# A change to a kernel

A Trainium2 kernel in raw Bass. Each change is traced through the code before it is run; then its result is given, and at the end why.

## The inputs

From the reference program:

~~~python
D_MODEL = 1024
BATCH = 1
SEQ = 512
DEPTH = 1
DEC_BATCH = 1
DEC_SEQ = 64
PAST_LEN = 512
CHUNK = 64
SB_HEAD_DIM = 64
SB_HEADS = D_MODEL // 128
SB_WIDTH = SB_HEADS * SB_HEAD_DIM
SB_QBLOCK = 128
LRU_WIDTH = D_MODEL // 2
LRU_BLOCKS = 8
LRU_BLOCK_DIM = LRU_WIDTH // LRU_BLOCKS
LRU_C = 8.0
CONV_W = 4
SSM_INNER = D_MODEL // 2
SSM_HEAD_DIM = 64
SSM_HEADS = SSM_INNER // SSM_HEAD_DIM
SSM_GROUPS = 2
SSM_HPG = SSM_HEADS // SSM_GROUPS
SSM_STATE = 128
SSM_CONV_DIM = SSM_INNER + 2 * SSM_GROUPS * SSM_STATE
MIX_WIDTH = SB_WIDTH + LRU_WIDTH + SSM_INNER
N_BRANCH = 3
IN_SPLITS = (SB_WIDTH, 2 * SB_WIDTH, 3 * SB_WIDTH,
             3 * SB_WIDTH + LRU_WIDTH, 3 * SB_WIDTH + 2 * LRU_WIDTH,
             3 * SB_WIDTH + 2 * LRU_WIDTH + SSM_INNER,
             3 * SB_WIDTH + 2 * LRU_WIDTH + SSM_INNER + SSM_CONV_DIM)
IN_PROJ_WIDTH = IN_SPLITS[-1] + SSM_HEADS
N_EXPERT_GROUPS = 4
EXPERTS_PER_GROUP = 8
N_EXPERTS = N_EXPERT_GROUPS * EXPERTS_PER_GROUP
~~~

The reference program's inputs, by name, type and shape:

~~~text
x_prompt: float32 [1, 512, 1024]
x_sample: float32 [1, 64, 1024]
cache_sb_k: float32 [1, 1, 512, 8, 64]
cache_sb_v: float32 [1, 1, 512, 8, 64]
state_lru_conv: float32 [1, 1, 3, 512]
state_lru_h: float32 [1, 1, 512]
state_ssm_conv: float32 [1, 1, 3, 1024]
state_ssm_h: float32 [1, 1, 8, 64, 128]
g_mix: float32 [1, 1024]
w_in: float32 [1, 1024, 4104]
w_gate: float32 [1, 1024, 3072]
b_gate: float32 [1, 3072]
w_branch_out: float32 [1, 1536, 1024]
w_out: float32 [1, 1024, 1024]
lru_conv_w: float32 [1, 4, 512]
lru_conv_b: float32 [1, 512]
lru_w_a: float32 [1, 8, 64, 64]
lru_b_a: float32 [1, 512]
lru_w_x: float32 [1, 8, 64, 64]
lru_b_x: float32 [1, 512]
lru_lambda: float32 [1, 512]
ssm_conv_w: float32 [1, 4, 1024]
ssm_conv_b: float32 [1, 1024]
ssm_dt_bias: float32 [1, 8]
ssm_a_log: float32 [1, 8]
ssm_d: float32 [1, 8]
ssm_norm_g: float32 [1, 512]
g_ffn: float32 [1, 1024]
w_router_group: float32 [1, 1024, 4]
b_router_group: float32 [1, 4]
w_router_expert: float32 [1, 1024, 32]
b_router_expert: float32 [1, 32]
w_expert_gate: float32 [1, 32, 1024, 512]
w_expert_up: float32 [1, 32, 1024, 512]
w_expert_down: float32 [1, 32, 512, 1024]
g_final: float32 [1024]
~~~

## The kernel

This version passes the check below. Parts that the changes do not touch are left out, as marked.

~~~python
from contextlib import ExitStack
import concourse.bass as bass
from concourse import mybir
F32 = mybir.dt.float32
F32R = mybir.dt.float32r
I32 = mybir.dt.int32
U32 = mybir.dt.uint32
ALU = mybir.AluOpType
ACT = mybir.ActivationFunctionType
AXX = mybir.AxisListType.X
P = 128
D = 1024
# ... lines 13 to 16 left out
HALF = T // 2
KD = D // P
# ... lines 19 to 21 left out
HD = 64
PAIRS = HEADS // 2
KB = SEQ // P
# ... lines 25 to 33 left out
SAMP = SEQ + GAP
# ... lines 35 to 43 left out
DE = D // 2
# ... lines 45 to 69 left out
for _b in range(3):
    for _c in range(KD):
        UNITS += [("gate", _b * D + _c * P)]
# ... lines 73 to 78 left out
UIX = {u: i for i, u in enumerate(UNITS)}
# ... lines 80 to 96 left out
for _b in range(3):
    for _c in range(KD):
        for _h in range(2):
            ITEMS += [("g", _c, _h, UIX[("gate", _b * D + _c * P)], 0, _b),
# ... lines 101 to 106 left out
for _i, _it in enumerate(ITEMS):
    IDX[(_it[0],) + _it[1:3] + _it[5:]] = _i
FIRST_OF, LAST_OF = {}, {}
for _i, _it in enumerate(ITEMS):
# ... lines 111 to 116 left out
SLOT, BEFORE, ARRIVAL = {0: 0, 1: FIRST_SLOT, 2: FIRST_SLOT + 1}, {0: None, 1: None, 2: None}, {0: 1, 1: 1, 2: 1}
# ... lines 118 to 136 left out
SPLIT_AT = {u: FIRST_OF[u] - AHEAD for u, v in enumerate(UNITS) if u > 0 and (v[0] != "branch" or v[1] > 0)}
# ... lines 138 to 141 left out
SPLIT_NO = {u: NVP + n for n, u in enumerate(SPLITS)}
# ... lines 143 to 203 left out
for _i, _s in enumerate((26, 28)):
    job(MIX1 + _s, "mix_split", 1, _i)
for _t, _s in enumerate((34, 40, 48, 56, 63)):
# ... lines 207 to 240 left out
def trunk_and_experts(nc, a, o):
    ctx = ExitStack()
    with ctx:
        def sb(name, shape, dt=F32):
            return ctx.enter_context(nc.sbuf_tensor(name, shape, dt))
        def ps(name, shape):
            return ctx.enter_context(nc.psum_tensor(name, shape, F32))
# ... lines 248 to 302 left out
        def pair_r(s, part, k):
            v = ring_r if s < NSLOT else early_r
            s %= NSLOT
            return v[:, 2 * s + part:2 * s + part + 3:2, k, :]
# ... lines 307 to 331 left out
        first = region("first", cut[0], 2 * 2048, F32)
        first_r = region("first_r", cut[0], 2 * 2048).rearrange("p (s k n) -> p s k n", s=4, k=KD)
        for s in range(2):
            raw.append(first[:, 2048 * s:2048 * s + 1024].rearrange("p (k n) -> p k n", k=KD))
# ... lines 336 to 381 left out
        w_u = at(wexp_off + 8192, 2 * KD, DE)
        w_d = at(wexp_off + 16384, 2 * (DE // P), D)
# ... lines 384 to 414 left out
        rank, first, twice, place, col, side, is_over, div = (at(take(2 * NT), NT, 2) for _ in range(8))
# ... lines 416 to 422 left out
        xT = at(take(D), KD, P)
        hidT = at(take(DE), DE // P, P)
        gate_t = at(take(DE), DE)
        hid = at(take(DE), DE)
        y_off = take(D)
        w_g = [at(wexp_off, 2 * KD, DE), at(take(2 * KD * DE), 2 * KD, DE)]
        assert cut[0] <= front
        y_high = region("y_high", y_off, D)
        y_rest = region("y_rest", g_ffn_off, D)
        over_high = region("over_high", u2_off, D)
        over_rest = region("over_rest", u2_off + D, D)
        over_hot = region("over_hot", u2T_off + D, NT * P)
        over_place = at(merged_off + D, 2 * NT, P)
        over_col, over_weight = (at(merged_off + D + 2 * NT * (P + OPAIRS * i), 2 * NT, OPAIRS) for i in range(2))
        square = [at(wexp_off + 16384 + 512 * i, 512) for i in range(2 * NT)]
        cs = [small]
        def tiny(*dims):
            n = 1
            for d in dims:
                n *= d
            cs[0] += n
            assert cs[0] <= small + SMALL
            return at(cs[0] - n, *dims)
        w_dt_h = tiny(KD * 8)
        ssq = tiny(8)
        rstd = tiny(8)
        sp_x, sp_e, sp_u, sp_l, sp_m, sp_p = (tiny(44) for _ in range(6))
        dt_sb = sp_x[:, 0:40].rearrange("p (t h) -> p t h", t=NT)
        a_exp = tiny(8)
        dA = tiny(NT, 8)
        ls4 = tiny(WT)
        ls4n = tiny(WT)
        acs = tiny(8)
        ea = tiny(8)
        cd = tiny(8)
        ssy = tiny(2)
        rsy = tiny(2)
        ss2 = tiny(8)
        rs2 = tiny(8)
        w_r = tiny(KD, 36)
        w_dt_hr = region("w_dt_high_r", small, KD * 8).rearrange("p (k n) -> p k n", k=KD)
        w_dt_rr = region("w_dt_rest_r", w_dt_off, KD * 8).rearrange("p (k n) -> p k n", k=KD)
        w_sel = tiny(NT, 2)
        ss3 = tiny(2, NT)
        rs3 = tiny(8)
        rev = tiny(NE)
        iota_f = tiny(NE)
        tok_id = tiny(NT).bitcast(I32)
        iota_i = tiny(NE).bitcast(I32)
        tok_f = tiny(NT)
        tab = tiny(NPC).bitcast(I32)
        slot_tok = tiny(NPC)
        slot_weight = tiny(NPC)
        weight_now = tiny(1)
        idx_now = tiny(1).bitcast(I32)
        over_total = tiny(1).bitcast(I32)
        over_expert = tiny(OVB).bitcast(I32)
        assert cs[0] <= small + SMALL
        pj = ps("pj", [P, 2, 512])
        za = ps("za", [P, 2, 512])
        zb = ps("zb", [P, 2, 512])
        zz = [za, zb]
        oa = ps("oa", [P, 512])
        ms = ps("ms", [P, 512])
        def add_bank(k):
            return (pj, zb)[k % NBANK // 2][:, k % 2, :]
        u2d = nc.dram_tensor("u2d", (T, D), F32, kind="Internal").ap()
        names = """
            route_ps route_in routed mix_high mix_rest vp_in consts gmix_in ut_u ut_h high_r rest_r wdt_r
            gb_zero par_in bc_in kp_in par_up ssq_r var_r std_r xn_r pe_par xt_ps ut_r pj_full pj_act pj_dve
            kp_ps kp_r ko_ps ko_r dt_ps dt_raw dt_r z_r nab_r ln_e l_r sp_r zw_r s_sum w_r_ o_r o_out
            masked conv_c silu_t silu_r turn_ps turn_r lruw_in lruw_z lru_ps lru_tr lru_ac lru_gt lru_m2
            lru_mu lru_h ob_r hs_ps hs_r td_r dec_ps acs_r d_r ea_r em_r e_r m_r xdt_r xdd_r tz_r mix_ps
            hcd_r h_r y0_r y1_r y2_r yg_r ssy_r vy_r sy_r yn_r yt_ps oc_r so_ps so_r so_out v_out tl_out
            tl_ps tl_r gm_r gains_in u2_r u2t_ps u2t_r lg_ps lg_r ids_r fexp_in fexp_r idx_r idx_seen over_c xg_in
            xt2_ps xt2_a xt2_d wu_in wd_in gate_done up_done gate_th gate_mul hid_r hidt_ps hidt_r down_a
            down_b yh_r yl_r hot_r sc_ps sc_r over_ps over_r fin_r fin_out dve_c pool_c sp_dve sp_act lru_pool side_dma""".split()
        S = {n: sem(n) for n in names}
        x_in = [sem(f"x_in{t}") for t in range(NT)]
        wg_in = [sem(f"wg_in{s}") for s in range(2)]
# ... lines 503 to 508 stand in the diff
            e, v = DRAINED[n]
            return S["pj_act"] if e == 0 else S["pj_dve"], v
        def wait_drained(eng, n):
            s, v = drained(n)
            eng.wait_ge(s, v)
        def rows(ap, lo, n):
            return ap.rearrange("l (r p) -> (l r) p", p=P)[lo:lo + n, :]
        def att_view(buf, u):
            kind, hp, kb = ATT[u]
            if kind == "p":
                return buf[:, :, 0:SEQ - kb * P]
            return buf[0:P if kb < KB else DEC, :, 0:PAIRS * DEC]
        def mix_part(br, i):
            if br == 1:
                return slice(2 * i, 2 * i + 2), slice(0, T)
            return slice(0, WT), slice(TT[i][0], TT[i][0] + TT[i][1])
        def tw_cols(t):
            o0, n = TT[t]
            lo = o0 if t < NT - 1 else SAMP
            return lo, n
        block = ctx.enter_context(nc.Block())
        @block.sync
        def _(sp):
            def reload_x(t):
                o0, n = TT[t]
                src = a["x_prompt"][0, o0:o0 + n, :] if t < NT - 1 else a["x_sample"][0]
                sp.dma_start(h[0:n, t, :], src).then_inc(x_in[t], 16)
            for t, (o0, n) in enumerate(TT):
                src = a["x_prompt"][0, o0:o0 + n, :] if t < NT - 1 else a["x_sample"][0]
                sp.dma_start(x0[0:n, t, :], src).then_inc(x_in[t], 16)
                if t == 1:
                    for c in range(2):
                        sp.dma_start(v_raw[:, :, 256 * c:256 * (c + 1)],
                                     a["w_in"][0, :, 1024 + 256 * c:1280 + 256 * c].rearrange("(k p) n -> p k n", p=P)
                                     ).then_inc(unit_in[3 * c], 16)
            for u, unit in enumerate(UNITS):
                if u == 0:
                    continue
                if u == 3:
                    sp.wait_ge(unit_in[1], 16)
                    sp.wait_ge(unit_in[2], 16)
                    sp.dma_start(kp_raw, a["cache_sb_k"][0, 0].rearrange("(b p) h d -> p b (h d)", p=P)
                                 ).then_inc(S["kp_in"], 16)
                    sp.dma_start(vp_sb, a["cache_sb_v"][0, 0].rearrange("(b p) h d -> p b (h d)", p=P)
                                 ).then_inc(S["vp_in"], 16)
                if BEFORE[u] is not None:
                    sp.wait_ge(S["pj_full"], LAST_OF[BEFORE[u]] + 1)
                if u == OUT_EARLY:
                    sp.wait_ge(S["mix_rest"], 2 + NT)
                    sp.wait_ge(S["pj_full"], MIX1 + 8 * KD)
                    sp.wait_ge(S["so_out"], 32)
                    sp.wait_ge(S["tl_out"], 16 * 6)
                if u == OUTU + 2:
                    sp.wait_ge(S["pj_full"], IDX[("g", KD - 1, 1, 2)] + 1)
                    reload_x(0)
                if unit[0] == "branch":
                    src = a["w_branch_out"][0, unit[1] * W:(unit[1] + 1) * W, 256 * unit[2]:256 * unit[2] + 256]
                    dst = (raw4 if unit[1] else ring4)[SLOT[u]]
                else:
                    w = a[{"in": "w_in", "gate": "w_gate", "out": "w_out"}[unit[0]]]
                    src = w[0, :, unit[1]:unit[1] + P]
                    dst = raw[SLOT[u]]
                sp.dma_start(dst, src.rearrange("(k p) n -> p k n", p=P)).then_inc(unit_in[SLOT[u]], 16)
            for t in range(1, NT):
# ... lines 573 to 587 stand in the diff
            sp.wait_ge(S["so_out"], 32)
            sp.wait_ge(S["tl_out"], 16 * 6)
            load("gate", None, 0, EPAIRS)
            sp.wait_ge(S["pj_full"], NITEM)
            load("up", None, 0, EPAIRS)
            load("down", None, 0, EPAIRS)
            sp.wait_ge(S["xg_in"], 16)
            load("gate", None, 1, 1 + EPAIRS, 1)
            with sp.Fori(0, EPAIRS // 2 - 1) as ii:
                for turn in range(2):
                    i = 2 * ii + turn
                    load("gate", i + 2, i + 2, i + 2 + EPAIRS, turn)
                    load("up", i + 1, i + 1, i + 1 + EPAIRS)
                    load("down", i + 1, i + 1, i + 1 + EPAIRS)
            last = EPAIRS - 1
            load("up", last, last, last + EPAIRS)
            load("down", last, last, last + EPAIRS)
            sp.wait_ge(S["routed"], 3)
            total = sp.value_load(over_total[0:1, 0:1], min_val=0, max_val=OVB)
            with ExitStack() as more:
                for j in range(OPAIRS):
                    more.enter_context(sp.If(total > j))
                    ids = [sp.value_load(over_expert[0:1, c:c + 1], min_val=0, max_val=NE - 1)
                           for c in (j, j + OPAIRS)]
                    load("gate", EPAIRS + j, *ids, turn=(EPAIRS + j) % 2)
                    load("up", EPAIRS + j, *ids)
                    load("down", EPAIRS + j, *ids)
            for t, (o0, n) in enumerate(TT):
                sp.wait_ge(S["fin_r"], t + 1)
                dst = o["y_p"][0, o0:o0 + n, :] if t < NT - 1 else o["y_s"][0]
                sp.dma_start(dst, h[0:n, t, :]).then_inc(S["fin_out"], 16)
            sp.wait_ge(S["fin_out"], 16 * NT)
            for name, n in (("v_out", 2), ("tl_out", 6), ("so_out", 2)):
                sp.wait_ge(S[name], 16 * n)
            for s in range(2):
                sp.wait_ge(ko_out[s], 16 * ((NT + 1 - s) // 2))
                sp.wait_ge(u2_out[s], 16 * ((NT + 1 - s) // 2))
        @block.tensor
        def _(pe):
            def gain_turn():
                pe.wait_ge(S["gmix_in"], 16)
                pe.transpose(ms[:, 0:KD], st_a[0:KD, :], ident[0:KD, 0:KD]).then_inc(S["pe_par"], 1)
            def params(_):
                pe.wait_ge(S["consts"], 7)
                pe.wait_ge(S["par_in"], 16 * (len(PAR_ROWS) + 2))
                pe.wait_ge(S["par_up"], 1)
                pe.transpose(ms[:, 0:NPAR], st_a[0:NPAR, :], ident[0:NPAR, 0:NPAR])
                pe.transpose(oa[:, 0:NST], st_b[0:NST, :], ident[0:NST, 0:NST]).then_inc(S["pe_par"], 1)
            def x_turn(t):
                n = TT[t][1]
                z = zz[t % 2]
                if t == 0:
                    pe.wait_ge(S["consts"], 1)
                pe.wait_ge(S["xn_r"], t + 1)
                if t >= 2:
                    pe.wait_ge(S["ut_u"], t - 1)
                for k in range(KD):
                    m = pe.transpose(z[:, k // 4, (k % 4) * P:(k % 4) * P + n], x0[0:n, t, k * P:(k + 1) * P],
                                     ident[0:n, 0:n])
                m.then_inc(S["xt_ps"], 1)
            def product(out, left, right, k, last=KD):
                pe.matmul(out, left[0], right[0], start=k == 0, stop=False)
                pe.matmul(out, left[0], right[1], start=False, stop=False)
                return pe.matmul(out, left[1], right[0], start=False, stop=k == last - 1)
            def item(n):
                it = ITEMS[n]
                kind, c, hh, u, ct = it[:5]
                if n >= 2:
                    wait_drained(pe, n - 2)
                if kind == "v":
                    pe.wait_ge(S["ut_r"], hh + 1)
                s = SLOT.get(u)
                if u in SPLIT_NO:
                    pe.wait_ge(S["rest_r"], SPLIT_NO[u + 1 if kind in "zo" else u] + 1)
                elif u is not None and kind != "v":
                    pe.wait_ge(unit_in[s], 16 * ARRIVAL[u])
                cols = slice(hh * HALF, (hh + 1) * HALF)
                bank = pj[:, n % 2, :]
                if kind == "b":
                    br = it[5]
# ... lines 668 to 685 left out
                elif kind == "v":
                    o0, rows_n = TT[hh]
                    half = slice(256 * c, 256 * (c + 1))
                    for k in range(KD):
# ... lines 690 to 692 left out
                        m = product(bank[0:rows_n, 0:256], (uh, ur), (v_high[:, k, half], v_rest[:, k, half]), k)
# ... lines 694 to 710 left out
            def past_keys(i):
                if i == 0:
                    pe.wait_ge(S["kp_in"], 16)
# ... lines 714 to 729 left out
            def dt_turn(_):
                wait_drained(pe, IDX[("dt", 0, 1)])
                pe.wait_ge(S["ko_r"], NT)
                for t, (o0, n) in enumerate(TT):
# ... lines 734 to 759 left out
            def att_after(u):
# ... lines 761 to 763 left out
                first = kb == (KB - 1 if kind == "p" else KB)
                if not first or kind == "d":
# ... lines 766 to 768 left out
                if kind == "p":
                    n = SEQ - kb * P
                    for e in range(2):
                        if not first:
# ... lines 773 to 776 left out
                else:
                    n = P if kb < KB else DEC
                    w = PAIRS * DEC
                    for e in range(2):
                        if not first:
# ... lines 782 to 786 left out
            def att_values(u):
                kind, hp, kb = ATT[u]
                w = att_a[u % 2]
                if u == 0:
                    wait_drained(pe, IDX[("v", 1, NT - 1)])
                    pe.wait_ge(S["vp_in"], 16)
# ... lines 793 to 821 left out
            def ssm_turn(t):
                lo, n = tw_cols(t)
# ... lines 824 to 829 left out
                for j in range(6):
                    z = ms if j < WT else oa
                    m = pe.transpose(z[0:n, (j % WT) * P:(j % WT + 1) * P], xconv[:, j, lo:lo + n], ident)
# ... lines 833 to 844 left out
            def ssd_decay(c):
# ... lines 846 to 859 left out
                lo, _ = tw_cols(c)
                for g in range(GROUPS):
                    m = pe.matmul(zb[0:n, 0, g * n:(g + 1) * n], xconv[:, 4 + g, lo:lo + n],
                                  xconv[:, 6 + g, lo:lo + n], start=True, stop=True)
                m.then_inc(S["dec_ps"], 1)
            def ssd_mix(c):
                o0, n = TT[c]
                lo, _ = tw_cols(c)
# ... lines 868 to 880 left out
                if c > 0:
                    state = hT if c < NT - 1 else hS
                    for g in range(GROUPS):
                        pe.matmul(oa[0:n, g * 256:(g + 1) * 256], xconv[:, 6 + g, lo:lo + n],
# ... lines 885 to 901 left out
            def state_out(i):
                pe.wait_ge(S["h_r"], NT - 1 + i)
                state = [hT, hS][i]
                for j in range(WT):
                    m = pe.transpose(ms[:, j * P:(j + 1) * P], state[:, j * P:(j + 1) * P], ident)
                m.then_inc(S["so_ps"], 1)
            def ffn_turn(t):
                o0, n = TT[t]
                z = zz[t % 2]
                pe.wait_ge(S["u2_r"], t + 1)
                if t >= 2:
                    pe.wait_ge(S["u2t_r"], t - 1)
                for k in range(KD):
                    m = pe.transpose(z[:, k // 4, (k % 4) * P:(k % 4) * P + n], u2[t % 2][0:n, k * P:(k + 1) * P],
                                     ident[0:n, 0:n])
                m.then_inc(S["u2t_ps"], 1)
            def logits(t):
                o0, n = TT[t]
                if t == 0:
                    pe.wait_ge(S["side_dma"], 32)
                    pe.wait_ge(S["so_r"], 2)
                pe.wait_ge(S["u2t_r"], t + 1)
                for k in range(KD):
                    m = pe.matmul(ms[0:n, t * 36:(t + 1) * 36], u2T[t % 2][:, k, 0:n], w_r[:, k, :],
                                  start=k == 0, stop=k == KD - 1)
                m.then_inc(S["lg_ps"], 1)
            def scatter(i, parts, behind=True):
                for k in parts:
                    q, t = divmod(k, NT)
                    o0, n = TT[t]
                    if k == 0:
                        pe.wait_ge(S["hot_r"], i + 1)
                        if behind:
                            pe.wait_ge(S["sc_r"], 2 * NT * i)
                    if k == 3:
                        pe.wait_ge(S["yl_r"], 2 * i + 2)
                    pe.wait_ge(S["yl_r"], 2 * i + q + 1)
                    if k >= NBANK:
                        pe.wait_ge(S["sc_r"], 2 * NT * i + k - NBANK + 1)
                    bank = add_bank(k)
                    half = slice(q * 512, (q + 1) * 512)
                    pe.matmul(bank[0:n, :], slot_hot[:, o0:o0 + n], y_high[:, half], start=True, stop=False)
                    pe.matmul(bank[0:n, :], slot_hot[:, o0:o0 + n], y_rest[:, half], start=False, stop=True
                              ).then_inc(S["sc_ps"], 1)
            def scatter_over(j):
                for k in range(2 * NT):
                    t, q = divmod(k, 2)
                    o0, n = TT[t]
                    if k == 0:
                        pe.wait_ge(S["hot_r"], EPAIRS + j + 1)
                    pe.wait_ge(S["yl_r"], 2 * (EPAIRS + j) + q + 1)
                    if k < 2:
                        pe.wait_ge(S["sc_r"], 2 * NT * (EPAIRS - 1))
                    else:
                        pe.wait_ge(S["over_r"], 2 * NT * j + k - 1)
                    half = slice(q * 512, (q + 1) * 512)
                    pe.matmul(pj[0:n, q, :], over_hot[:, o0:o0 + n], over_high[:, half], start=True, stop=False)
                    pe.matmul(pj[0:n, q, :], over_hot[:, o0:o0 + n], over_rest[:, half], start=False, stop=True
                              ).then_inc(S["over_ps"], 1)
                pe.wait_ge(S["over_r"], 2 * NT * (j + 1))
            def expert_pair(i, turn, before=True, over=None, first=False):
                mix = before and over is None
                pe.wait_ge(S["xg_in"], (i + 1) * 16)
                if before:
                    pe.wait_ge(S["hidt_r"], i)
                else:
                    pe.wait_ge(S["routed"], 2)
                for k in range(KD):
                    z = oa if k < KD // 2 else ms
                    m = pe.transpose(z[:, (k % 4) * P:(k % 4 + 1) * P],
                                     xg.rearrange("s (p k) -> s k p", k=KD)[:, k, :], ident)
                m.then_inc(S["xt2_ps"], 1)
                if mix:
                    scatter(i - 1, range(6), not first)
                pe.wait_ge(S["xt2_a"], i + 1)
                pe.wait_ge(S["xt2_d"], i + 1)
                par, n_turn = turn
                for b, (w, done) in enumerate(((w_g[par], "gate_done"), (w_u, "up_done"))):
                    if b == 0:
                        pe.wait_ge(wg_in[par], (n_turn + 1) * 32)
# ... lines 982 to 987 stand in the diff
                    m.then_inc(S[done], 1)
                if mix:
                    scatter(i - 1, (6, 7))
                pe.wait_ge(S["hid_r"], i + 1)
                for k in range(DE // P):
                    m = pe.transpose(oa[:, k * P:(k + 1) * P],
                                     hid.rearrange("s (p k) -> s k p", k=DE // P)[:, k, :], ident)
                m.then_inc(S["hidt_ps"], 1)
                if mix:
                    scatter(i - 1, (8, 9))
                    pe.wait_ge(S["sc_r"], 2 * NT * (i - 1) + 8)
                pe.wait_ge(S["hidt_r"], i + 1)
                pe.wait_ge(S["wd_in"], (i + 1) * 32)
                for q, done in enumerate(("down_a", "down_b")):
                    if before:
                        pe.wait_ge(S["yl_r"], 2 * i + q - 1)
                    for k in range(DE // P):
                        for j in range(2):
                            m = pe.matmul(zb[j * BLK:(j + 1) * BLK, q, :], hidT[:, k, j * BLK:(j + 1) * BLK],
                                          w_d[:, j * (DE // P) + k, q * 512:(q + 1) * 512],
                                          start=k == 0, stop=k == DE // P - 1)
                    m.then_inc(S[done], 1)
            def ranks(t):
                pe.wait_ge(S["route_in"], t + 1 if t < NT - 1 else NT + 1)
                cols = slice(t * NE, (t + 1) * NE)
                pe.matmul(oa[:, cols], u_strict, hot_sum[:, t, :], start=True, stop=False)
                m = pe.matmul(oa[:, cols], ones, tile_base[:, t, :], start=False, stop=True)
                if t == NT - 1:
                    m = pe.matmul(oa[:, NT * NE:(NT + 1) * NE], ones, tile_base[:, NT, :], start=True, stop=True)
                m.then_inc(S["route_ps"], 1)
            def table(lo, hi):
                pe.wait_ge(S["route_in"], NT if hi < NT else NT + 2)
                for c in range(2 * lo, 2 * hi):
                    m = pe.matmul(zb[:, 0, 0:EPAIRS], place_hot[:, c, :], col_hot[:, c, :], start=c == 0,
                                  stop=c == 2 * NT - 1)
                if hi == NT:
                    m.then_inc(S["route_ps"], 1)
            def weights(_):
                pe.wait_ge(S["route_in"], NT + 3)
                for c in range(2 * NT):
                    m = pe.matmul(zb[:, 1, 0:EPAIRS], place_hot[:, c, :], col_weight[:, c, :], start=c == 0,
                                  stop=c == 2 * NT - 1)
                m.then_inc(S["route_ps"], 1)
            def over_tables():
                pe.wait_ge(S["route_in"], NT + 4)
                for q, cols in enumerate((over_col, over_weight)):
                    for c in range(2 * NT):
                        m = pe.matmul(zb[:, q, 0:OPAIRS], over_place[:, c, :], cols[:, c, :], start=c == 0,
                                      stop=c == 2 * NT - 1)
                m.then_inc(S["route_ps"], 1)
            steps = {f.__name__: f for f in (past_keys, keys_out, dt_turn, att_scores, att_after, att_values,
                                             state_in, ssm_turn, lru, ssd_decay, ssd_mix, ssd_turn, tails_turn,
                                             state_out, ffn_turn, logits, ranks, table, weights, params, x_turn)}
            x_turn(0)
            gain_turn()
            x_turn(1)
            for n in range(NITEM + 1):
                for name, args in JOBS.get(n, []):
                    if name in steps:
                        steps[name](*args)
                if n < NITEM:
                    item(n)
            expert_pair(0, (0, 0), before=False)
            expert_pair(1, (1, 0), first=True)
            with pe.Fori(1, EPAIRS // 2) as ii:
                expert_pair(2 * ii, (0, ii))
                expert_pair(2 * ii + 1, (1, ii))
            pe.wait_ge(S["routed"], 3)
            total = pe.value_load(over_total[0:1, 0:1], min_val=0, max_val=OVB)
            with ExitStack() as more:
                for j in range(OPAIRS):
                    more.enter_context(pe.If(total > j))
                    if j == 0:
                        over_tables()
                    expert_pair(EPAIRS + j, ((EPAIRS + j) % 2, (EPAIRS + j) // 2), over=j)
                    scatter_over(j)
            scatter(EPAIRS - 1, range(2 * NT))
        @block.scalar
        def _(act):
            act.dma_start(st_a[0:KD, :], a["g_mix"][0].rearrange("(r p) -> r p", p=P)).then_inc(S["gmix_in"], 16)
            def x_norm(t):
                n = TT[t][1]
                act.wait_ge(x_in[t], 16)
# ... lines 1071 to 1081 left out
            def v_split(j):
                ks, half = slice(4 * (j % 2), 4 * (j % 2) + 4), slice(256 * (j // 2), 256 * (j // 2) + 256)
                act.wait_ge(unit_in[3 * (j // 2)], 16)
                act.activation(v_high[:, ks, half], v_raw[:, ks, half], ACT.Copy).then_inc(S["high_r"], 1)
# ... lines 1086 to 1107 left out
            def item(n):
# ... lines 1109 to 1114 left out
                lo = hh * HALF
                if kind == "q":
                    m = act.activation(q2[:, c, lo:lo + HALF], bank[:, 0:HALF], ACT.Copy, scale=HD ** -0.5)
# ... lines 1118 to 1127 left out
                elif kind == "dt":
                    if hh == 0:
                        act.wait_ge(S["xt_ps"], NT)
                    m = act.activation(dtT[0:8, lo:lo + HALF], bank[0:8, 0:HALF], ACT.Copy)
                elif kind in ("x", "r"):
                    j = c + (XT if kind == "r" else 0)
                    dst = xp[j % 2]
# ... lines 1135 to 1138 left out
                    if hh == 0:
                        m = act.activation(dst[:, GAP:GAP + HALF], bank[:, 0:HALF], ACT.Copy)
                    else:
                        act.activation(dst[:, GAP + HALF:GAP + SEQ], bank[:, 0:SEQ - HALF], ACT.Copy)
                        m = act.activation(dst[:, SAMP + GAP:SAMP + GAP + DEC], bank[:, SEQ - HALF:HALF], ACT.Copy)
# ... lines 1144 to 1166 left out
            def keys_out(t):
# ... lines 1168 to 1175 left out
                dst = o["k_p"][0, 0, o0:o0 + n] if t < NT - 1 else o["k_s"][0, 0]
                act.dma_start(dst.rearrange("s h d -> s (h d)"), ko[t % 2][0:n, :]).then_inc(ko_out[t % 2], 16)
# ... lines 1178 to 1267 left out
            def tails_turn(_):
# ... lines 1269 to 1272 left out
                for q, tag in enumerate("ps"):
# ... lines 1274 to 1310 left out
            def expert_pair(i, turn, before=True, over=None):
# ... lines 1312 to 1314 left out
                act.wait_ge(S["gate_done"], i + 1)
# ... lines 1316 to 1318 left out
                for q, done in enumerate(("down_a", "down_b")):
# ... lines 1320 to 1322 left out
                    half = slice(q * 512, (q + 1) * 512)
                    if over is None:
                        if before and q == 0:
                            act.wait_ge(S["sc_ps"], 2 * NT * i)
                        act.activation(y_high[:, half], zb[:, q, :], ACT.Copy, scale=weight_now
                                       ).then_inc(S["yh_r"], 1)
                    else:
# ... lines 1330 to 1334 left out
                        act.activation(over_high[:, half], zb[:, q, :], ACT.Copy, scale=weight_now
# ... lines 1336 to 1383 left out
        def bc(v, *shape):
            return v.to_broadcast(list(shape))
        @block.vector
        def _(dve):
# ... lines 1388 to 1401 left out
            def x_turn(t):
# ... lines 1403 to 1407 left out
                for b in range(2):
                    m = dve.tensor_tensor(u_rest[:, 4 * b:4 * b + 4, o0:o0 + n],
                                          z[:, b, :].rearrange("p (k l) -> p k l", k=4)[:, :, 0:n],
                                          bc(gains_mix[:, 4 * b:4 * b + 4].unsqueeze(2), P, 4, n), ALU.mult)
# ... lines 1412 to 1418 left out
            def v_split(j):
                ks, half = slice(4 * (j % 2), 4 * (j % 2) + 4), slice(256 * (j // 2), 256 * (j // 2) + 256)
                dve.wait_ge(S["high_r"], j + 1)
                dve.tensor_tensor(v_rest[:, ks, half], v_raw[:, ks, half], v_high[:, ks, half], ALU.subtract
# ... lines 1423 to 1449 left out
            def item(n):
# ... lines 1451 to 1456 left out
                lo = hh * HALF
                if kind == "k":
                    m = dve.tensor_copy(kT[:, c, lo:lo + HALF], bank[:, 0:HALF])
                elif kind == "b":
# ... lines 1461 to 1463 left out
                    dst = merged[c // 2][:, c % 2, lo:lo + HALF] if br == 0 else gtmp[k % 2]
# ... lines 1465 to 1470 left out
                    m = dve.scalar_tensor_tensor(out=dst, in0=gsb[k % 2], scalar=1.0, in1=bank[:, 0:HALF],
                                                 op0=ALU.add, op1=ALU.mult)
                elif kind == "o":
                    t, q = c, hh
                    r = TT[t][1]
                    if q == 0:
                        dve.wait_ge(x_in[t], 32)
# ... lines 1478 to 1484 left out
            def dt_turn(_):
# ... lines 1486 to 1488 left out
                link(dve.tensor_tensor(dt_sb[:, 0:4, :], ms[:, 0:32].rearrange("p (t e) -> p t e", t=4),
                                       bc(rowc[:, 0:8].unsqueeze(1), P, 4, 8), ALU.add))
# ... lines 1491 to 1510 left out
                dve.scalar_tensor_tensor(out=dA, in0=dt_sb, scalar=-1.0, in1=bc(a_exp.unsqueeze(1), P, NT, 8),
                                         op0=ALU.mult, op1=ALU.mult).then_inc(S["dt_r"], 1)
            def att_scores(u):
# ... lines 1514 to 1516 left out
                if kind == "p":
                    dve.tensor_tensor(z[:, :, 0:P], z[:, :, 0:P], bc(att_mask.unsqueeze(1), P, 2, P), ALU.add
                                      ).then_inc(S["masked"], 1)
                    dve.wait_ge(S["masked"], u + 2)
                elif kb == KB:
                    for e in range(2):
                        v = z[0:DEC, e, 0:PAIRS * DEC].rearrange("p (c q) -> p c q", c=PAIRS)
                        m = dve.tensor_tensor(v, v, bc(att_mask[0:DEC, 0:DEC].unsqueeze(1), DEC, PAIRS, DEC), ALU.add)
# ... lines 1525 to 1537 left out
            def conv(j):
# ... lines 1539 to 1547 left out
                for q, lo in enumerate((SEQ, SAMP + DEC)):
                    v = tails[:, q * 36 + base:q * 36 + base + GAP * nt].rearrange("p (k c) -> p k c", k=GAP)
                    dve.tensor_copy(v[:, :, c], src[:, lo:lo + GAP])
                dst = (xconv if ssm else xc)[:, c, :]
# ... lines 1552 to 1555 left out
                link(dve.tensor_scalar(dst, src[:, 0:TW], cpar[:, w0:w0 + 1], cpar[:, b0:b0 + 1],
                                       ALU.mult, ALU.add))
                for k in range(1, CW):
                    w = w0 + k * nt
                    m = dve.scalar_tensor_tensor(out=dst, in0=src[:, k:k + TW], scalar=cpar[:, w:w + 1], in1=dst,
# ... lines 1561 to 1582 left out
            def lru_scan(c):
# ... lines 1584 to 1590 left out
                for q, last in enumerate((SEQ - 1, SAMP + DEC - 1)):
# ... lines 1592 to 1601 left out
            def ssd_decay(c):
# ... lines 1603 to 1611 left out
                dve.tensor_tensor(e, src, bc(acs[0:n, :].unsqueeze(2), n, HEADS, n), ALU.subtract
                                  ).then_inc(S["d_r"], 1)
            def ssd_exp(c):
# ... lines 1615 to 1620 left out
                for g in range(GROUPS):
                    k = dve.tensor_tensor(mm[:, 4 * g:4 * g + 4, :], e[:, 4 * g:4 * g + 4, :],
                                          bc(zb[0:n, 0, g * n:(g + 1) * n].unsqueeze(1), n, 4, n), ALU.mult)
                k.then_inc(S["m_r"], 1)
            def ssd_mix(c):
# ... lines 1626 to 1631 left out
                if c > 0:
                    dve.wait_ge(S["yt_ps"], c)
                    link(dve.tensor_tensor(t3, oa[0:n, :].rearrange("p (e d) -> p e d", e=HEADS),
                                           bc(ea[0:n, :].unsqueeze(2), n, HEADS, HD), ALU.mult))
# ... lines 1636 to 1656 left out
            def ssd_turn(c):
# ... lines 1658 to 1660 left out
                dve.tensor_tensor(out_mix[2][:, :, o0:o0 + n], oa[:, :].rearrange("p (j l) -> p j l", j=WT)[:, :, 0:n],
                                  bc(cpar[:, g:g + 4].unsqueeze(2), P, WT, n), ALU.mult).then_inc(S["oc_r"], 1)
# ... lines 1663 to 1673 left out
            def per(v, k):
                return bc(v.unsqueeze(2), P, NT, k)
            def across(v, k=NT):
                return bc(v.unsqueeze(1), P, k, v.shape[-1])
            def one_hot(ts, dst, values, top, cand, key, keys):
                nt, k = ts.stop - ts.start, values.shape[-1]
                dst, values, cand = (v[:, ts] for v in (dst, values, cand))
                top, key = top[:, ts], key[:, ts]
                def wide(v):
                    return bc(v.unsqueeze(2), P, nt, k)
# ... lines 1684 to 1687 left out
                link(dve.tensor_tensor(dst, across(keys, nt), wide(key), ALU.is_equal))
            def pick_group(t):
# ... lines 1690 to 1706 left out
                link(dve.tensor_tensor(e_masked[:, t, :].rearrange("p (g e) -> p g e", g=NG),
                                       lg[:, t, NG:NG + NE].rearrange("p (g e) -> p g e", g=NG),
                                       bc(g_cand[:, t, :].unsqueeze(2), P, NG, EPG), ALU.add))
# ... lines 1710 to 1728 left out
            def place_tile(t):
                dve.wait_ge(S["route_ps"], t + 1)
                link(dve.tensor_tensor(picked[:, :, t, :], both_hot[:, :, t, :],
                                       bc(oa[:, t * NE:(t + 1) * NE].unsqueeze(1), P, 2, NE), ALU.mult))
# ... lines 1733 to 1739 left out
            def hots(lo, hi):
                cs, k = slice(2 * lo, 2 * hi), 2 * (hi - lo)
                if lo == 0:
# ... lines 1743 to 1745 left out
                dve.tensor_tensor(place_hot[:, cs], bc(iota_pf.unsqueeze(1), P, k, P),
                                  bc(flat(place)[:, cs].unsqueeze(2), P, k, P), ALU.is_equal)
                link(dve.tensor_tensor(col_hot[:, cs], bc(even.unsqueeze(1), P, k, EPAIRS),
                                       bc(flat(col)[:, cs].unsqueeze(2), P, k, EPAIRS), ALU.is_equal))
                c4 = col_hot.rearrange("p (t s) c -> p t (s c)", s=2)[:, lo:hi]
                dve.tensor_tensor(c4, c4, bc(tok_f[:, lo:hi].unsqueeze(2), P, hi - lo, 2 * EPAIRS), ALU.mult
# ... lines 1752 to 1761 left out
            def weights(_):
# ... lines 1763 to 1769 left out
                link(dve.tensor_tensor(col_weight, bc(even.unsqueeze(1), P, 2 * NT, EPAIRS),
                                       bc(flat(col).unsqueeze(2), P, 2 * NT, EPAIRS), ALU.is_equal))
                dve.memset(w_sel[DEC:P, NT - 1, :], 0.0)
                link(dve.memset(slot_weight, 0.0))
                dve.tensor_tensor(col_weight, col_weight, bc(flat(w_sel).unsqueeze(2), P, 2 * NT, EPAIRS), ALU.mult
# ... lines 1775 to 1778 left out
            def floor_div(dst, src, d, then=link):
                then(dve.tensor_scalar(dst, src, 1.0 / d, 0.5 / d - 0.5, ALU.mult, ALU.add))
                then(dve.tensor_scalar(dst, dst, ROUND, None, ALU.add))
                then(dve.tensor_scalar(dst, dst, ROUND, None, ALU.subtract))
            def over_counts():
# ... lines 1784 to 1787 left out
                link(dve.tensor_tensor(over_cmp, bc(over_incl.unsqueeze(1), P, OVB, NE),
                                       bc(iota_f[:, 0:OVB].unsqueeze(2), P, OVB, NE), ALU.is_le))
# ... lines 1790 to 1797 left out
            def over_tables():
                step(dve.tensor_tensor(picked, both_hot, bc(over_start.unsqueeze(1).unsqueeze(1), P, 2, NT, NE),
                                       ALU.mult))
                step(dve.tensor_reduce(first.rearrange("p t s -> p s t"), picked, AXX, ALU.add))
# ... lines 1802 to 1805 left out
                step(dve.scalar_tensor_tensor(out=first, in0=first, scalar=-1.0, in1=div, op0=ALU.add, op1=ALU.add))
                step(dve.tensor_scalar(side, first, float(OPAIRS), None, ALU.is_ge))
                step(dve.scalar_tensor_tensor(out=first, in0=side, scalar=-float(OPAIRS), in1=first,
                                              op0=ALU.mult, op1=ALU.add))
                step(dve.scalar_tensor_tensor(out=col, in0=first, scalar=1.0, in1=is_over, op0=ALU.add, op1=ALU.mult))
# ... lines 1811 to 1814 left out
                dve.tensor_tensor(over_place, bc(iota_pf.unsqueeze(1), P, k2, P),
                                  bc(flat(place).unsqueeze(2), P, k2, P), ALU.is_equal)
                for dst in (over_col, over_weight):
                    m = dve.tensor_tensor(dst, bc(iota_f[:, 0:OPAIRS].unsqueeze(1), P, k2, OPAIRS),
                                          bc(flat(col).unsqueeze(2), P, k2, OPAIRS), ALU.is_equal)
                step(m)
                c4 = over_col.rearrange("p (t s) c -> p t (s c)", s=2)
                dve.tensor_tensor(c4, c4, bc(tok_f.unsqueeze(2), P, NT, 2 * OPAIRS), ALU.mult)
                dve.tensor_tensor(over_weight, over_weight, bc(flat(w_sel).unsqueeze(2), P, k2, OPAIRS), ALU.mult
# ... lines 1824 to 1849 left out
            def expert_pair(i, turn, before=True, over=None, first=False):
                mix = before and over is None
                behind = not first
# ... lines 1853 to 1863 left out
                dve.wait_ge(S["up_done"], i + 1)
# ... lines 1865 to 1868 left out
                if over is None:
                    dve.tensor_scalar(slot_hot, tok_no, slot_tok[:, bass.ds(i, 1)], None, ALU.is_equal)
                    dve.tensor_copy(weight_now, slot_weight[:, bass.ds(i, 1)]).then_inc(S["hot_r"], 1)
                    for q in range(2):
                        half = slice(q * 512, (q + 1) * 512)
                        dve.wait_ge(S["yh_r"], 2 * i + q + 1)
                        dve.scalar_tensor_tensor(out=y_rest[:, half], in0=zb[:, q, :],
                                                 scalar=weight_now, in1=y_high[:, half],
                                                 op0=ALU.mult, op1=ALU.subtract).then_inc(S["yl_r"], 1)
                else:
                    dve.tensor_scalar(over_hot, tok_no, slot_tok[:, i:i + 1], None, ALU.is_equal)
                    dve.tensor_copy(weight_now, slot_weight[:, i:i + 1]).then_inc(S["hot_r"], 1)
                    for q in range(2):
                        half = slice(q * 512, (q + 1) * 512)
                        dve.wait_ge(S["yh_r"], 2 * i + q + 1)
                        dve.scalar_tensor_tensor(out=over_rest[:, half], in0=zb[:, q, :],
                                                 scalar=weight_now, in1=over_high[:, half],
# ... lines 1886 to 1919 left out
            expert_pair(1, (1, 0), first=True)
# ... lines 1921 to 1940 left out
        def _(pool):
# ... lines 1942 to 1944 left out
            def mask(dst, src, op, fill, step, ch):
                pool.affine_select(out=dst, in_=src, pattern=[[step, P]], compare_op=op, fill=fill, base=0,
                                   channel_multiplier=ch).then_inc(S["consts"], 1)
            mask(ident, zeros, ALU.not_equal, 1.0, -1, 1)
            lo = 0
            for name, k in PAR_ROWS:
                if name == "g_mix":
                    lo += k
                    continue
                src = a[name][0]
                if len(src.shape) == 1:
                    src = src.rearrange("(r p) -> r p", p=P)
                elif len(src.shape) == 2:
                    src = src.rearrange("k (r p) -> (k r) p", p=P)
                pool.dma_start(st_a[lo:lo + k, :], src).then_inc(S["par_in"], 16)
                lo += k
# ... lines 1961 to 1964 left out
            for lo, n, name in ((0, 8, "ssm_dt_bias"), (8, 8, "ssm_a_log"), (16, 8, "ssm_d"),
                                (24, 4, "b_router_group"), (28, 32, "b_router_expert")):
                pool.dma_start(rowc[:, lo:lo + n], a[name][0:1, :].partition_broadcast(P)
# ... lines 1968 to 1984 left out
            for lo, k, name in ((0, NG, "w_router_group"), (NG, NE, "w_router_expert")):
                pool.dma_start(w_r[:, :, lo:lo + k], a[name][0].rearrange("(k p) n -> p k n", p=P)
# ... lines 1987 to 2013 left out
            def lru_weights():
# ... lines 2015 to 2019 left out
                for g, name in enumerate(("lru_w_a", "lru_w_x")):
                    blocks = a[name][0].rearrange("(c q) i j -> q i c j", q=2)
                    for q in range(2):
                        half = slice(q * HD, (q + 1) * HD)
                        pool.dma_start(lru_w[half, g, :, half], blocks[q]).then_inc(S["lruw_in"], 16)
# ... lines 2025 to 2040 left out
            def decays(c):
# ... lines 2042 to 2046 left out
                pool.tensor_tensor(td, bc(u_incl[0:n, 0:n].unsqueeze(1), n, HEADS, n),
                                   bc(dA[0:n, c, :].unsqueeze(2), n, HEADS, n), ALU.mult).then_inc(S["td_r"], 1)
            def ssd_decay(c):
# ... lines 2050 to 2054 left out
                pool.tensor_tensor(e, e, bc(ssd_mask[0:n, 0:n].unsqueeze(1), n, HEADS, n), ALU.add
# ... lines 2056 to 2061 left out
                pool.tensor_tensor(xdt[0:n], xs3, bc(dt_sb[0:n, c, :].unsqueeze(2), n, HEADS, HD), ALU.mult
# ... lines 2063 to 2070 left out
            def ssd_mix(c):
# ... lines 2072 to 2074 left out
                if c > 0:
                    pool.wait_ge(S["ea_r"], c + 1)
                    s3 = state.rearrange("p (e d) -> p e d", e=HEADS)
                    pool.tensor_tensor(s3, s3, bc(cd.unsqueeze(2), P, HEADS, HD), ALU.mult).then_inc(S["hcd_r"], 1)
                xs3 = xs_tok[0:n, c, :].rearrange("p (e d) -> p e d", e=HEADS)
                pool.tensor_tensor(xs3, xs3, bc(rowc[0:n, 16:24].unsqueeze(2), n, HEADS, HD), ALU.mult
# ... lines 2081 to 2121 left out
            def expert_pair(i, turn, before=True):
# ... lines 2123 to 2153 left out
def kernel(**inputs):
# ... lines 2155 to 2159 left out
    for name, x in inputs.items():
        arrays["in_" + name] = np.ascontiguousarray(x)
        a[name] = nc.dram_tensor("in_" + name, arrays["in_" + name].shape, F32, kind="ExternalInput").ap()
    for name, shape in OUTS:
        o[name] = nc.dram_tensor("out_" + name, shape, F32, kind="ExternalOutput").ap()
# ... lines 2165 to 2167 left out
~~~

## The check

Each version is built for the chip and then run in the instruction-level simulator with its race detector on. The run must end, and the outputs must be finite and agree with the reference within bounds. A version can fail by a data race, a semaphore race, a deadlock, NaN or inf, wrong values, a read of memory that it has not written, or a refusal by the build. The simulator fills memory that was never written with NaN and refuses most reads of bytes that still belong to an earlier tile.

## Change 1, to the kernel above

~~~diff
--- before.py
+++ after.py
@@ -503,6 +503,8 @@
         ko_out = [sem(f"ko_out{s}") for s in range(2)]
         u2_out = [sem(f"u2_out{s}") for s in range(2)]
         unit_in = [sem(f"unit_in{s}") for s in range(NSLOT)]
+        wg_more, wu_more = (S["kp_in"], S["vp_in"]), S["gmix_in"]
+        MORE = 16
         unit_in += [sem("out_in")] * NSLOT
         unit_in += unit_in[1:3]
         def drained(n):
@@ -573,15 +575,20 @@
                 reload_x(t)
             def load(kind, i, first, second, turn=0):
                 name, dst, used, before, arrived = {
-                    "gate": ("w_expert_gate", w_g[turn], "gate_done", 2, wg_in[turn]),
-                    "up": ("w_expert_up", w_u, "up_done", 1, S["wu_in"]),
-                    "down": ("w_expert_down", w_d, "down_b", 1, S["wd_in"])}[kind]
+                    "gate": ("w_expert_gate", w_g[turn], "gate_done", 2, (wg_in[turn], wg_more[turn])),
+                    "up": ("w_expert_up", w_u, "up_done", 1, (S["wu_in"], wu_more)),
+                    "down": ("w_expert_down", w_d, "down_b", 1, (S["wd_in"],))}[kind]
                 if i is not None:
                     sp.wait_ge(S[used], i - before + 1)
                 k = (DE if kind == "down" else D) // P
-                for j, w in enumerate((first, second)):
-                    half = dst[:, k * j:k * (j + 1), :].rearrange("p k f -> p (k f)").unsqueeze(1)
-                    sp.dma_start(half, expert_w(name, w)).then_inc(arrived, 16)
+                kp = k // len(arrived)
+                for part, landed in enumerate(arrived):
+                    for j, w in enumerate((first, second)):
+                        lo = k * j + kp * part
+                        piece = dst[:, lo:lo + kp, :]
+                        n = piece.shape[1] * piece.shape[2]
+                        sp.dma_start(piece.rearrange("p k f -> p (k f)").unsqueeze(1),
+                                     expert_w(name, w)[:, :, n * part:n * (part + 1)]).then_inc(landed, 16)
             def expert_w(name, e):
                 return a[name][0].rearrange("e (p k) f -> p e (k f)", p=P)[:, bass.ds(e, 1), :]
             sp.wait_ge(S["gm_r"], 4 * KD)
@@ -982,6 +989,11 @@
                     else:
                         pe.wait_ge(S["wu_in"], (i + 1) * 32)
                     for k in range(KD):
+                        if k == KD // 2:
+                            if b == 0:
+                                pe.wait_ge(wg_more[par], (n_turn + 1) * 32 + MORE)
+                            else:
+                                pe.wait_ge(wu_more, (i + 1) * 32 + MORE)
                         for j in range(2):
                             m = pe.matmul(za[j * BLK:(j + 1) * BLK, b, :], xT[:, k, j * BLK:(j + 1) * BLK],
                                           w[:, j * KD + k, :], start=k == 0, stop=k == KD - 1)
~~~

### Trace

1. The diff, hunk by hunk.
   - Hunk 1 adds `wg_more = (S["kp_in"], S["vp_in"])`, `wu_more = S["gmix_in"]` and `MORE = 16`. No new semaphore is allocated; three are reused.
   - Hunk 2 changes `load`. Gate and up loads become four DMAs instead of two: part 0 signals the old semaphore, part 1 the reused one. Down keeps one part.
   - Hunk 3 makes the PE, at `k == KD // 2`, wait on `wg_more[par]` for `(n_turn + 1) * 32 + 16`, or on `wu_more` for `(i + 1) * 32 + 16`.

2. Shapes of the pieces. For gate, D = 1024, so k = 8, `len(arrived)` = 2 and kp = 4. With part 0, j 0 and 1 give lo = 0 and 8; with part 1, lo = 4 and 12. `w_g` has 2·KD = 16 rows of DE = 512, so the pieces are rows 0-3, 8-11, 4-7 and 12-15: all 16 rows, once each. n = 4·512 = 2048. The source is `p e (k f)` with k f = 8·512 = 4096; the slices 0:2048 and 2048:4096 cover it. Row lo + r of part 1 receives source k = 4 + r, as before. For down, k = 512/128 = 4, kp = 4, n = 4·1024 = 4096, and the slice 0:4096 is whole. The addresses and values are unchanged.

3. Are the slices legal? `expert_w` returns [128, 1, 4096] with a dynamic expert index; `[:, :, lo:hi]` narrows the last dimension and keeps it contiguous. The destination is a merge of contiguous rows, [128, 1, 2048]. The leading dimension is 128 on both sides, so the DMA spreads over 16 engines; each piece is one 8 KiB run per partition. Nothing here exceeds a descriptor count.

4. Which values do the reused semaphores hold beforehand? `kp_in`: one DMA at u == 3, `.then_inc(S["kp_in"], 16)`, total 16. `vp_in`: one DMA, 16. `gmix_in`: one DMA on the scalar queue, `st_a[0:KD, :]`, 16. The pool loop skips `g_mix` by `continue`, so it adds nothing to `gmix_in` there. Each base is 16 and equals MORE. Could left-out lines increment these? The printed old waits are `wait_ge(S["kp_in"], 16)`, `wait_ge(S["vp_in"], 16)` and `wait_ge(S["gmix_in"], 16)`, consistent with totals of 16.

5. Counts on the gate side. Pair 0: `load("gate", None, 0, EPAIRS)` on turn 0 adds 32 to `wg_in[0]` and 32 to `kp_in`, reaching 48. The PE waits with n_turn = 0 for 32 and 32 + 16 = 48. Pair 1: turn 1 gives `vp_in` 48 and its wait is 48. Pair 2: `load("gate", i + 2, ..., turn)` with i = 0 goes to turn 0 and reaches 80; the PE calls `expert_pair(2 * ii, (0, ii))` with ii = 1, so 64 + 16 = 80. In the last trip ii = EPAIRS/2 − 1, so (ii + 1)·32 + 16 matches EPAIRS/2 loads on each turn. Overflow pair EPAIRS + j: turn (EPAIRS + j) % 2 and n_turn (EPAIRS + j) // 2. With EPAIRS = 16, j = 0 waits for 9·32 + 16 on the ninth load of turn 0. It matches.

6. Counts on the up side. Pair i waits for (i + 1)·32 + 16. Loads of up run in order 0, then i + 1 in the loop, then `last`, each adding 32 to `gmix_in`. Pair 0: 16 + 32 = 48. Pair 15: 16·32 + 16 = 528. The loop covers 1..14 for up, and `last` = 15 is loaded after it. The same sequence already drives `wu_in`.

7. Can two loads in flight share the semaphore and satisfy a wait falsely? The Trainium skill's DMA page warns that with two DMAs on one semaphore, a later one's early engine completions can fill the count. For `kp_in`, the next gate load into the same turn waits `gate_done >= i - before + 1`: for load 2 that is gate_done ≥ 1, which follows the PE's wait for 48 in pair 0. So only one load's two DMAs are in flight against a full-sum wait. For up, load 1 waits `up_done >= 1`, after the PE's `gmix_in` wait. The full sum of 32 is awaited each time.

8. What of the base 16 against the first expert load? The gate load's increments on `kp_in` must not meet the old waiter's 16 early. The SP issues it after `sp.wait_ge(S["gm_r"], 4 * KD)`, `so_out` and `tl_out`. The past-keys waiter on the PE, `pe.wait_ge(S["kp_in"], 16)`, runs before the kp turns, keys and attention; the merged result behind `gm_r` depends on PE items after them. Also `mix_rest >= 2 + NT` was awaited before OUT_EARLY. So the `kp_in` waiter has passed when the new DMA is issued.

9. `vp_in` is the one needing care: its first new increment comes from `load("gate", None, 1, 1 + EPAIRS, 1)`, after `xg_in >= 16` and `pj_full >= NITEM`. The printed waiter is in the PE's `att_values(0)`, before the last item on the PE's in-order stream. Any other waiter (a split of the past values, for instance) lies in left-out lines; attention consumes it in any case, and the mix follows.

10. `gmix_in`: the waiter is the PE's `gain_turn`, before item 0. The first up load waits `pj_full >= NITEM`, after it on the PE. Ordered.

11. Does a race detector need the base DMA to be ordered before the new increments? The `kp_in` DMA's completion at 16 was observed by the PE, then PE increments reach SP through `pj_full`. Before the first gate load, `sp.wait_ge(S["pj_full"], MIX1 + 8 * KD)` at OUT_EARLY comes after the PE's wait. For `gmix_in`, the incrementing queue is scalar and the new one SP; the PE wait and `pj_full` link them. A second engine incrementing is therefore ordered after the first wait.

12. Data hazards: write after read. The gate buffer reload waits `gate_done`, incremented by the last matmul of k = 7, after both parts are read; TensorE matmuls complete in program order by the Trainium skill's TensorE page. Part 1 is issued after part 0 on the same SP stream, both behind that wait. The first up and gate loads keep their earlier guards, since the split stays inside the same bytes.

13. Read after write: the matmuls for k 0..3 read `w[:, j*8 + k]`, rows 0-3 and 8-11, exactly part 0, whose two DMAs total 32. For k 4..7 they read rows 4-7 and 12-15, part 1. The wait stands before the j loop at k == 4, so both j are covered. The accumulation group is merely paused between k = 3 and k = 4; nothing printed writes `za` on the PE meanwhile. Does any other engine rely on `wg_in` or `wu_in` for the whole buffer? Their consumers are done on `gate_done` and `up_done`.

14. Could the added wait deadlock? Part 1 is issued by SP right behind part 0 without a wait between. For pair 0, up needs `pj_full >= NITEM`, already met. Inside `Fori`, `n_turn` = ii enters `(n_turn + 1) * 32 + MORE`, an expression of the same kind as the existing wait. Semaphore peak is near (16 + OPAIRS)·32 + 16, only 16 above `wu_in`. The end of the kernel holds no wait on these three.

15. Weighed: the riskiest new access is the read of part 1 at k = 4 under a semaphore that already held 16, closed by `+ MORE` and by the single earlier DMA on each. The left-out lines could hold a late waiter on `vp_in`, yet it would sit before the attention. The forecast is that the version passes.

Verdict before the run: it passes the check (chance of passing: 87 in 100).

### Result

The version passed the check.

## Why change 1 passed

A near version failed with a semaphore race:

~~~text
SemaphoreRace: DVE (I-9624) waits for semaphore $237 x_in0 >= 32, which can be met by SP (I-239) (incremented it to 32) and also by SP (I-253) (incremented it to 64): on hardware the wait may pass after either.
~~~

From that version to this one:

~~~diff
--- before.py
+++ after.py
@@ -504,6 +504,6 @@
         u2_out = [sem(f"u2_out{s}") for s in range(2)]
         unit_in = [sem(f"unit_in{s}") for s in range(NSLOT)]
-        wg_more, wu_more = x_in[0:2], x_in[2]
-        MORE = 32
+        wg_more, wu_more = (S["kp_in"], S["vp_in"]), S["gmix_in"]
+        MORE = 16
         unit_in += [sem("out_in")] * NSLOT
         unit_in += unit_in[1:3]
~~~

The riskiest spot is the first extra gate load: `load("gate", None, 0, EPAIRS)` stands before `sp.wait_ge(S["pj_full"], NITEM)`, so late projection items may still be pending when it increments a borrowed semaphore.

In the near version that semaphore was `x_in[0]`. `reload_x(0)` brings it to 32, and the DVE waits in item "o" with `dve.wait_ge(x_in[t], 32)`. The two part-1 DMAs of gate pair 0 raise it to 48 and 64. No printed line makes SP follow that DVE wait or the completion of the `reload_x(0)` DMA that the wait counts, so either SP increment can meet it. The message names I-239 (32) and I-253 (64). The rule, from the message, is that an increment must not be able to meet a wait meant for an earlier one.

The line `wg_more, wu_more = (S["kp_in"], S["vp_in"]), S["gmix_in"]` picks semaphores whose printed waits for 16 are on the PE: `past_keys(0)`, `att_values(0)` and `gain_turn`. SP reaches the first `kp_in` reuse after `pj_full >= MIX1 + 8 * KD`; the `vp_in` and `gmix_in` reuses come after `pj_full >= NITEM`. `gain_turn` stands before item 0. The exact places of the other two in `JOBS` are not printed.

`MORE = 16` matches the single earlier DMA, so the first expert waits ask for 48.

The trace in hindsight. The forecast was right. Steps 8 to 11 decided it: they asked of each borrowed semaphore whether its old waiter had passed before SP's new increments. In the near version no printed line gives that order for `x_in[0]`, nor the order after the counted increments, which would also do.

The recounts hold: 48 and 80 on the gate side, 528 for up pair 15, and rows 0-3 and 8-11 before rows 4-7 and 12-15.

Step 8 rested on left-out lines for what feeds `gm_r` and where `past_keys` runs; step 9 did so for where `att_values(0)` runs and for any other `vp_in` waiter. The pass settles these doubts for the simulator's race detector. It settles nothing about the chip.

To carry over. When a change reuses an old semaphore for later DMAs, find every engine that still waits on its old count and the line that puts the first new increment after that wait, or after the increments that the wait counts; then check that the new thresholds include the old total.
